# A change to a kernel

A Trainium2 kernel in raw Bass. Each change is traced through the code before it is run; then its result is given, and at the end why.

## The inputs

From the reference program:

~~~python
D_MODEL = 2048
BATCH = 1
SEQ = 512
DEPTH = 1
PLE_DIM = 256
MLA_HEADS = 8
QK_NOPE = 128
QK_ROPE = 64
V_HEAD = 128
Q_LORA = 512
KV_LORA = 256
ROPE_THETA = 10000.0
Q_BLOCK = 128
SGU_GROUPS = 8
SGU_GROUP_DIM = 128
CHUNK = 128
MLA_WIDTH = MLA_HEADS * V_HEAD
SGU_WIDTH = SGU_GROUPS * SGU_GROUP_DIM
MIX_WIDTH = MLA_WIDTH + SGU_WIDTH
OFF_CKV = Q_LORA
OFF_KR = Q_LORA + KV_LORA
OFF_U = OFF_KR + QK_ROPE
OFF_V = OFF_U + SGU_WIDTH
IN_COLS = OFF_V + SGU_WIDTH
PEER_HEADS = 8
PEER_KEYS = 128
PEER_QDIM = 256
PEER_TOPK = 16
N_EXPERTS = PEER_KEYS * PEER_KEYS
EPS = 1e-6
kernel_name = "hymba_mla_sgu_peer_ple_block"
_drawn_inputs = setup_inputs
def setup_inputs(seed: int = 0) -> dict:
    key = jax.random.key(seed)
    ks = iter(jax.random.split(key, 40))
    def nrm(shape, scale):
        return jax.random.normal(next(ks), shape, dtype=jnp.float32) * scale
    def gain(shape):
        return 1.0 + nrm(shape, 0.02)
    L = DEPTH
    x = nrm((BATCH, SEQ, D_MODEL), 1.0)
    p = nrm((DEPTH, BATCH, SEQ, PLE_DIM), 1.0)
    positions = (jax.random.randint(next(ks), (BATCH, 1), 0, 4096, dtype=jnp.int32)
                 + jnp.arange(SEQ, dtype=jnp.int32)[None, :])
    return {
        "x": x,
        "p": p,
        "positions": positions,
        "g_mix": gain((L, D_MODEL)),
        "w_in": nrm((L, D_MODEL, IN_COLS), D_MODEL ** -0.5),
        "g_cq": gain((L, Q_LORA)),
        "w_uq": nrm((L, Q_LORA, MLA_HEADS * (QK_NOPE + QK_ROPE)), Q_LORA ** -0.5),
        "g_ckv": gain((L, KV_LORA)),
        "w_ukv": nrm((L, KV_LORA, MLA_HEADS * (QK_NOPE + V_HEAD)), KV_LORA ** -0.5),
        "g_ln_sgu": gain((L, SGU_GROUPS, SGU_GROUP_DIM)),
        "b_ln_sgu": nrm((L, SGU_GROUPS, SGU_GROUP_DIM), 0.02),
        "w_sgu": nrm((L, SGU_GROUPS, CHUNK, CHUNK), CHUNK ** -0.5),
        "b_sgu": gain((L, SGU_GROUPS, CHUNK)),
        "g_out_attn": gain((L, MLA_WIDTH)),
        "g_out_sgu": gain((L, SGU_WIDTH)),
        "w_out": nrm((L, MIX_WIDTH, D_MODEL), MIX_WIDTH ** -0.5),
        "g_ffn": gain((L, D_MODEL)),
        "w_peer_q": nrm((L, D_MODEL, PEER_HEADS * PEER_QDIM), D_MODEL ** -0.5),
        "peer_k1": nrm((L, PEER_HEADS, PEER_KEYS, PEER_QDIM // 2), (PEER_QDIM // 2) ** -0.5),
        "peer_k2": nrm((L, PEER_HEADS, PEER_KEYS, PEER_QDIM // 2), (PEER_QDIM // 2) ** -0.5),
        "peer_u": nrm((L, N_EXPERTS, D_MODEL), D_MODEL ** -0.5),
        "peer_v": nrm((L, N_EXPERTS, D_MODEL), PEER_HEADS ** -0.5),
        "g_ple": gain((L, D_MODEL)),
        "w_ple_gate": nrm((L, D_MODEL, D_MODEL), D_MODEL ** -0.5),
        "w_ple_proj": nrm((L, PLE_DIM, D_MODEL), PLE_DIM ** -0.5),
        "g_final": gain((D_MODEL,)),
    }
def setup_inputs(seed=0):
    import zlib
    import numpy as np
    out = dict(_drawn_inputs(seed))
    spreads = {}
    factors = {'g_cq': 3.633,
     'g_ckv': 2.765,
     'g_ln_sgu': 23.554,
     'b_ln_sgu': 25.01,
     'b_sgu': 16.718,
     'g_out_attn': 10.805,
     'g_out_sgu': 11.006,
     'g_ffn': 10.756,
     'g_ple': 64.0,
     'g_final': 7.494}
    for name, (base, spread) in spreads.items():
        noise = np.random.default_rng([zlib.crc32(name.encode()), seed]).standard_normal(out[name].shape)
        drawn = base * np.exp(spread * noise) if base else spread * noise
        out[name] = __import__('jax').numpy.asarray(drawn.astype(out[name].dtype))
    for name, factor in factors.items():
        out[name] = (out[name] * factor).astype(out[name].dtype)
    return out
~~~

## The kernel

This version passes the check below. Parts that the changes do not touch are left out, as marked.

~~~python
import math
import concourse.bass as bass
from concourse import mybir
from contextlib import ExitStack, contextmanager
P = 128
T = 512
NT = T // P
D = 2048
KD = D // P
HEADS = 8
ROPE_D = 64
QL, KVL = 512, 256
KQ, KKV = QL // P, KVL // P
SGU_TILES = 8
TOPK = 16
KEYS = 128
EPS = 1e-6
TD = 384
NTD = TD // P
PICKS = HEADS * TOPK
# ... lines 21 to 34 stand in the diff
def two_pi_parts():
    parts, left = [], 2 * PI
    for _ in range(3):
        scale = 2.0 ** (8 - math.frexp(left)[1])
        parts.append(math.floor(left * scale) / scale)
# ... lines 40 to 45 left out
S0 = {}
CUM = {-2: 0, -1: 0}
_n = 0
for _name, _marks in STREAM:
    S0[_name] = _n
    for _m in _marks:
        CUM[_n] = CUM[_n - 1] + _m
# ... lines 53 to 60 left out
class Steps:
    def __init__(self, eng, sem):
        self.eng, self.sem, self.base, self.k = eng, sem, 0, 0
# ... lines 64 to 69 left out
    def loop(self, count, per):
        start = self.base + self.k
        with self.eng.Fori(0, count) as i:
            self.base, self.k = start + i * per, 0
            yield i
            assert self.k == per, (self.k, per)
        self.base, self.k = start + count * per, 0
def trunk_layer(nc, a, stream, out, gates_dram, pre_dram):
    F, R, U32, I32 = mybir.dt.float32, mybir.dt.float32r, mybir.dt.uint32, mybir.dt.int32
# ... lines 79 to 82 left out
    KB = 1024
    def at(name, shape, dt, offset):
        return nc.alloc_sbuf_tensor_at(name, [P] + shape, dt, offset=base + offset)
    H0, A0, RING0, W0, M0, C0 = 0, 32 * KB, 96 * KB, 144 * KB, 176 * KB, 192 * KB
    hT = at("hT", [KD, T], F, H0)
# ... lines 88 to 103 left out
    wL = [at(f"wL{i}", [2048], R, RING0 + (32 + 8 * i) * KB) for i in range(2)]
    mixT = at("mixT", [KD, T], F, W0)
    cqH = at("cqH", [KQ, T], R, W0)
# ... lines 107 to 120 stand in the diff
    projT = at("projT", [KD, T], F, W0 + 16 * KB)
    diag_out = at("diag_out", [NT, P], F, W0)
    sgu_rows = at("sgu_rows", [3, 8, P], F, M0)
    wsT = at("wsT", [8, P], F, M0 + 12 * KB)
    cosT = at("cosT", [T], F, M0 + 4 * KB)
    sinT = at("sinT", [T], F, M0 + 6 * KB)
    krT = at("krT", [T], F, M0 + 8 * KB)
    rstdB = at("rstdB", [T], F, M0 + 10 * KB)
    diag = at("diag", [NT, P], F, M0)
    prob = [at(f"prob{i}", [T], F, M0 + 2 * i * KB) for i in range(2)]
    probT = [at(f"probT{i}", [T], F, M0 + (12 + 2 * i) * KB) for i in range(2)]
# ... lines 132 to 149 stand in the diff
    idx_d = at("idx_d", [NTD, P], U32, C0 + 2 * KB)
    idx_s = at("idx_s", [P], U32, C0 + 2 * KB + 1536)
    pre_in = [at(f"pre_in{i}", [TD], F, C0 + 2 * KB * i) for i in range(2)]
    gate_in = [at(f"gate_in{i}", [TD], F, C0 + 4 * KB + 1536 * i) for i in range(2)]
    ut = [at(f"ut{i}", [TD], F, C0 + 7 * KB + 1536 * i) for i in range(2)]
    ssum = at("ssum", [T], F, C0 + 8 * KB)
    rstd = at("rstd", [T], F, C0 + 10 * KB)
    ident = at("ident", [P], F, C0 + 12 * KB)
# ... lines 158 to 160 left out
    dots = at("dots", [P], F, C0 + 13 * KB)
    pick_w = at("pick_w", [P], F, C0 + 13 * KB + 512)
# ... lines 163 to 169 left out
    rtok = at("rtok", [NT], F, C0 + 14 * KB + 1408)
# ... lines 171 to 173 left out
    with ctx:
        ps = ctx.enter_context(nc.psum_tensor("ps", [P, 8, 512], F))
        def sem(name):
            return ctx.enter_context(nc.semaphore(name))
# ... lines 178 to 188 left out
        act_scaled, act_hi, act_lo = sem("act_scaled"), sem("act_hi"), sem("act_lo")
# ... lines 190 to 199 left out
        h_mixed, a_read = sem("h_mixed"), sem("a_read")
        tok_done, tok_ready, u_scaled, sgu_scaled = sem("tok_done"), sem("tok_ready"), sem("u_scaled"), sem("sgu_scaled")
        chunk_scaled = sem("chunk_scaled")
# ... lines 203 to 209 stand in the diff
        gates_zeroed = [sem(f"gates_zeroed{i}") for i in range(2)]
        gates_added = [sem(f"gates_added{i}") for i in range(2)]
        gates_loaded = [sem(f"gates_loaded{i}") for i in range(2)]
        gelu_done, act_gated, act_whi, act_wlo, h_acc = (
# ... lines 214 to 220 stand in the diff
        sig_done, h_gated = sem("sig_done"), sem("h_gated")
        row_summed, row_mean, row_root, row_diag, row_spread = (
            sem("row_summed"), sem("row_mean"), sem("row_root"), sem("row_diag"), sem("row_spread"))
# ... lines 224 to 230 left out
        _at = 0
# ... lines 232 to 234 left out
        NORMS = {"mix": 0, "cq": 1, "ckv": 2, "sgu": 3, "attn": 4, "ffn": 4, "ple": 5, "final": 6}
        N_SC = {}
        _at = 0
# ... lines 238 to 241 left out
        def _(sp):
            def load(n, src, parity):
                sp.wait_ge(lo_ready, n - 1)
                sp.dma_start(raw[parity][:, :], src).then_inc(raw_loaded[parity], 16)
            sp.dma_start(raw[0][:, 0:1024], stream["v"][0, :, 0:1024]).then_inc(first_loaded, 16)
            sp.dma_start(gains[:, :], a["gains"]).then_inc(gains_loaded, 16)
            for i in range(8):
                sp.dma_start(hT[:, 2 * i:2 * i + 2, :], a["x"][:, 2 * i:2 * i + 2, :]).then_inc(x_loaded[i], 16)
                if i == 0:
                    sp.dma_start(raw[0][:, 1024:2048], stream["v"][0, :, 1024:2048]).then_inc(raw_loaded[0], 16)
                if i == 1:
                    sp.dma_start(raw[1][:, :], stream["v"][1, :, :]).then_inc(raw_loaded[1], 16)
# ... lines 254 to 257 left out
            with sp.Fori(0, 8) as i:
                for j in range(2):
                    load(S0["out"] + 2 * i + j, stream["out"][2 * i + j, :, :], j)
            def load_head(h):
# ... lines 262 to 270 stand in the diff
                for b in range(2):
                    load(nu + ROUTE_U + 2 * i + b, stream["pu"][ROUTE_U + 2 * i + b, :, :], b)
            gates_rows = gates_dram.rearrange("(p c) t -> p c t", c=KEYS)
            def load_chunk(c, b):
                if isinstance(c, int):
                    sp.wait_ge(pre_stored[b], (c - b) * 8 + 16)
                if not (isinstance(c, int) and c < 2):
                    sp.wait_ge(act_wlo, c - 1)
                sp.dma_start(pre_in[b][:, :], pre_dram[c, :, :]).then_inc(pre_loaded[b], 16)
                sp.dma_start(gate_in[b][:, :], gates_rows[:, c, :]).then_inc(gates_loaded[b], 16)
            for c in range(KEYS - GROUP, KEYS):
                load(nu + c, stream["pu"][c, :, :], c % 2)
                if c == KEYS - GROUP:
                    for b in range(2):
                        sp.wait_ge(gates_added[b], 16 * NTD * TOPK * HEADS // 2)
                load_chunk(c - KEYS + GROUP, c % 2)
            def load_values(g, last=False):
                for q in range(GROUP):
# ... lines 289 to 291 left out
                    elif q == 3:
                        sp.wait_ge(tile_done, CUM[S0["pv"] + GROUP * (NGROUPS - 1) - 1])
                        sp.dma_start(pRaw[:, :, :], a["p"]).then_inc(p_loaded, 16)
            load_values(0)
            for b in range(2):
                sp.wait_ge(pre_stored[b], 8 * KEYS)
# ... lines 298 to 305 left out
            for half in range(2):
                t = slice(256 * half, 256 * half + 256)
                for i in range(4):
                    sp.wait_ge(out_ready, 16 * half + 4 * i + 4)
                    sp.dma_start(out[:, 4 * i:4 * i + 4, t], hT[:, 4 * i:4 * i + 4, t]).then_inc(out_stored, 16)
            sp.wait_ge(out_stored, 16 * 8)
        @block.gpsimd
        def _(pool):
# ... lines 314 to 317 left out
            pool.dma_start(sgu_rows[:, :, :, :].rearrange("p a b c -> p (a b c)"),
                           a["rows"].partition_broadcast(P)).then_inc(rows_loaded, 16)
# ... lines 320 to 327 left out
            pool.wait_ge(act_lo, KD)
            pool.wait_ge(sq_ready, KD)
# ... lines 330 to 342 left out
            for b in range(2):
                pool.wait_ge(gates_zeroed[b], 8 * KEYS * TD // 2048)
            pool.wait_ge(rope_ready, 5)
            pool.wait_ge(sgu_ready, 8)
            pool.wait_ge(act_lo, N_SC["sgu"])
# ... lines 348 to 354 stand in the diff
                h, r = divmod(n, NTD * TOPK)
                t, k = divmod(r, TOPK)
                if r == 0:
                    pool.wait_ge(routed, h + 1)
                    if h >= 1:
                        pool.wait_ge(gates_added[(h - 1) % 2], 16 * NTD * TOPK * ((h + 1) // 2))
                c = h * TOPK + k
# ... lines 362 to 385 stand in the diff
            def hi(n, parity, used):
                act.wait_ge(raw_loaded[parity], (n - parity) * 8 + 16)
                if not (isinstance(used, int) and used <= 0):
                    act.wait_ge(tile_done, used)
                A(wH[parity][:, :], raw[parity][:, :], ACT.Copy).then_inc(hi_ready, 1)
            def square(name, k, src):
# ... lines 392 to 394 left out
                A(sq[k0(k) % 2][:, :], src, ACT.Square).then_inc(sq_ready, 1)
            def root(name):
                act.wait_ge(mean_ready, NORMS[name] + 1)
                dst = rstd_of(name)
                A(dst[:, :], dst[:, :], ACT.Sqrt).then_inc(root_ready, 1)
            def row_root_of(n, t):
                act.wait_ge(row_mean, n)
                A(rtok[:, t], rtok[:, t], ACT.Sqrt).then_inc(row_root, 1)
            def split_hi(name, order, dst):
                for j, k in enumerate(order):
                    act.wait_ge(act_scaled, j + 1)
                    A(dst[:, k, :], tmp[j % 2][:, :], ACT.Copy).then_inc(act_hi, 1)
            def gain_hi(name, k):
                A(aH[:, k, :], hT[:, k, :], ACT.Copy, scale=gain(name, k)).then_inc(act_hi, 1)
# ... lines 409 to 411 left out
            A(wH[0][:, 0:1024], raw[0][:, 0:1024], ACT.Copy).then_inc(first_hi, 1)
            act.wait_ge(gains_loaded, 16)
            for k in range(KD):
# ... lines 415 to 417 left out
                if k == 0:
                    act.wait_ge(raw_loaded[0], 16)
                    A(wH[0][:, 1024:2048], raw[0][:, 1024:2048], ACT.Copy).then_inc(hi_ready, 1)
# ... lines 421 to 423 left out
                if k == 5:
# ... lines 425 to 427 left out
                    A(causalR[:, :], rstd[:, 0:P], ACT.Copy).then_inc(consts_ready, 1)
            hi(2, 0, CUM[0])
            root("mix")
            for cb in range(2):
                for n in range(max(2, S0["v"] + 4 * cb), S0["v"] + 4 * cb + 4):
                    hi(n + 1, (n + 1) % 2, CUM[n - 1])
                if cb == 0:
                    act.wait_ge(tok_ready, 1)
                for tt in range(NT):
                    act.wait_ge(tile_done, 7 * cb + 4 + tt)
                    A(vtok[:, tt, cb * 512:cb * 512 + 512], ps[:, tt, :], ACT.Gelu_apprx_tanh,
                      scale=rtok[:, tt:tt + 1]).then_inc(v_gelu, 1)
# ... lines 440 to 495 left out
            for n in range(ITEMS + 3):
                if n == 6:
                    hi(S0["out"] + 1, 1, CUM[S0["out"] - 1])
                if n < ITEMS:
# ... lines 500 to 503 left out
                    A(prob[n % 2][:, 0:w], ps[:, n % 3, 0:w], ACT.Exp, bias=nbias[:, n:n + 1], scale=SCALE,
                      accum_out=rsum[:, n:n + 1]).then_inc(exp_done, 1)
                m = n - 2
                if 0 <= m < ITEMS:
# ... lines 508 to 511 left out
                    A(probT[m % 2][:, 0:w], ps[:, 3 + m % 2, 0:w], ACT.Copy).then_inc(pt_copied, 1)
# ... lines 513 to 521 left out
            for g in range(SGU_TILES):
                A(aH[:, 8 + g, :], mixT[:, 8 + g, :], ACT.Copy).then_inc(act_hi, 1)
                if g == 0:
                    act.wait_ge(o_copied, HEADS)
# ... lines 526 to 529 left out
            def mixed_square(i, j):
                act.wait_ge(h_mixed, 2 * i + j + 1)
                act.wait_ge(sq_added, N_SQ["ffn"] - 1 + 2 * i + j)
                A(sq[j][:, :], hT[:, 2 * i + j, :], ACT.Square).then_inc(sq_ready, 1)
# ... lines 534 to 548 left out
            def gelu(uc, b):
                act.wait_ge(chunk_scaled, uc + 1)
                A(ut[b][:, :], ut[b][:, :], ACT.Gelu_apprx_tanh).then_inc(gelu_done, 1)
            def store_chunk(uc, b):
                act.wait_ge(gelu_done, uc + 1)
                act.dma_start(pre_dram[uc, :, :], ut[b][:, :]).then_inc(pre_stored[b], 16)
# ... lines 555 to 559 left out
            HS = 2 + HEAD_U
            def head(h, b, i, m, first=False):
                n = S0["head"] + HS * h
                at_n = lambda j: CUM[m + j] + 2 * HS * i
# ... lines 564 to 569 stand in the diff
                A(pqT[b][:, 0, :], ps[:, 0, :], ACT.Copy).then_inc(pq_copied, 1)
                hi(n + 2, 0, at_n(0))
                if not first:
                    store_chunk(HEAD_U * h - 1, 1)
                    gate_exps(h - 1)
                act.wait_ge(tile_done, at_n(1))
                A(pqT[b][:, 1, :], ps[:, 1, :], ACT.Copy).then_inc(pq_copied, 1)
# ... lines 577 to 582 left out
            act.wait_ge(tok_ready, 2)
# ... lines 584 to 587 left out
            nu = S0["pu"] - ROUTE_U
            def u_beat(c, b, m, i):
                hi(nu + c + 1, 1 - b, CUM[m - 1] + 2 * i)
                gelu(c - 1, 1 - b)
                store_chunk(c - 1, 1 - b)
            def weight_hi(c, j, b, src):
                act.wait_ge(act_gated, c + 1)
# ... lines 595 to 609 stand in the diff
                hi(nv + GROUP * g + q + 1, (q + 1) % 2, CUM[m + q - 1] + 4 * GROUP * i)
                if isinstance(g, int) and (g, q) == (0, 0):
                    gelu(KEYS - 1, 1)
                    store_chunk(KEYS - 1, 1)
                if not tail:
# ... lines 615 to 623 stand in the diff
                        v_beat(2 * i + 1 + b, q, 1 - b, nv + GROUP * (1 + b), i)
            g = NGROUPS - 1
            for q in range(GROUP):
                v_beat(g, q, 1, nv + GROUP * g, 0, tail=True)
                if q == 0:
                    for r in range(4):
                        act.wait_ge(back_done, r + 1)
                        A(hT[:, 4 * r:4 * r + 4, TD:T], ps[:, BACK[r], :].rearrange("p (a b) -> p a b", a=4),
                          ACT.Copy).then_inc(back_copied, 1)
                    act.wait_ge(back_copied, 4)
                if q == 5:
                    act.wait_ge(p_loaded, 16)
                    A(pH[:, :, :], pRaw[:, :, :], ACT.Copy).then_inc(p_hi, 1)
# ... lines 637 to 640 left out
            act.wait_ge(h_acc, 16 * g + KD)
            square("ple", KD - 1, hT[:, KD - 1, :])
            gain_hi("ple", KD - 1)
            for s in range(2):
# ... lines 645 to 648 left out
                for m in range(8):
                    act.wait_ge(tile_done, CUM[n - 1] + m + 1)
                    A(projT[:, 8 * s + m, :], ps[:, 2 + m % 4, :], ACT.Copy).then_inc(proj_copied, 1)
            def gate_tile(i, j):
# ... lines 653 to 656 left out
                A(tmp[j][:, :], tmp[j][:, :], ACT.Sigmoid).then_inc(sig_done, 1)
                act.wait_ge(h_gated, 2 * i + j + 1)
                act.wait_ge(sq_added, N_SQ["final"] - 1 + 2 * i + j)
                A(sq[j][:, :], hT[:, 2 * i + j, :], ACT.Square).then_inc(sq_ready, 1)
# ... lines 661 to 667 left out
            for half in range(2):
                t = slice(256 * half, 256 * half + 256)
                for j in range(2):
                    n = 14 + 2 * half + j
                    act.wait_ge(g_scaled, n + 1)
                    A(tmp[j][:, t], tmp[j][:, t], ACT.Sigmoid).then_inc(sig_done, 1)
                    act.wait_ge(h_gated, n + 1)
                    act.wait_ge(sq_added, N_SQ["final"] - 1 + n)
                    A(sq[j][:, t], hT[:, 14 + j, t], ACT.Square).then_inc(sq_ready, 1)
                row_root_of(2 + half, slice(2 * half, 2 * half + 2))
        @block.vector
        def _(dve):
# ... lines 680 to 683 left out
            def lo(n, parity):
                dve.wait_ge(hi_ready, n + 1)
                V.tensor_tensor(wL[parity][:, :], raw[parity][:, :], wH[parity][:, :].bitcast(F), ALU.subtract).then_inc(lo_ready, 1)
# ... lines 687 to 704 left out
            def row_inverse(n, t, diag=diag):
# ... lines 706 to 708 left out
                count = t.stop - t.start
# ... lines 710 to 733 left out
            def token_rms(n, bank):
                dve.wait_ge(tok_done, n)
                V.tensor_copy(rtok[:, :], ps[:, bank, 0:NT]).then_inc(tok_ready, 1)
# ... lines 737 to 871 left out
            for g in range(SGU_TILES):
                V.scalar_tensor_tensor(mixT[:, 8 + g, :], mixT[:, 8 + g, :], gain("sgu", g), rstdB[:, :],
                                       ALU.mult, ALU.mult).then_inc(sgu_scaled, 1)
            lo(S0["out"], 0)
            ITEMS = HEADS * NT
            for n in range(ITEMS + 1):
                if n == 8:
                    lo(S0["out"] + 1, 1)
                if n < ITEMS:
# ... lines 881 to 884 left out
                    V.tensor_scalar(nbias[:, n:n + 1], smax[:, n:n + 1], -SCALE, None, ALU.mult).then_inc(nbias_ready, 1)
                if n >= 1:
# ... lines 887 to 891 left out
                    V.tensor_scalar(prob[m % 2][:, 0:w], prob[m % 2][:, 0:w], rinv[:, m:m + 1], None, ALU.mult).then_inc(p_ready, 1)
# ... lines 893 to 898 left out
            def sgu_lo(g):
                dve.wait_ge(act_hi, N_SC["sgu"] + g + 1)
                V.tensor_tensor(aL[:, 8 + g, :], mixT[:, 8 + g, :], aH[:, 8 + g, :].bitcast(F), ALU.subtract).then_inc(act_lo, 1)
# ... lines 902 to 914 left out
            def residual(i, j, split=True):
# ... lines 916 to 918 left out
                V.tensor_tensor(hT[:, 2 * i + j, :], hT[:, 2 * i + j, :], ps[:, j, :], ALU.add).then_inc(h_mixed, 1)
# ... lines 920 to 928 left out
            add_square("ffn", 14)
            lo(S0["out"] + 16, 0)
            for k in range(KD - 1):
                gain_lo("ffn", k)
# ... lines 933 to 939 stand in the diff
                st.settle()
                dve.wait_ge(ps_done, 2 * h + s + 1)
                hold()
                for t in range(NT):
                    st.did(V.max(top[:, s, t, 0:8], unit(b, s, t)))
# ... lines 945 to 955 left out
            def key_indices(h, s):
                st.settle()
                hold()
                for t in range(NT):
                    ins = V.max_index(top_at[:, s, t, 8:16], top[:, s, t, 8:16], rest[:, s * NT + t, :])
                    if (s, t) == (1, NT - 1):
                        ins.then_inc(tops_done, 1)
                    else:
                        st.did(ins)
            def pair_sums(h):
# ... lines 966 to 969 left out
                dve.wait_ge(tops_done, h + 1)
# ... lines 971 to 1012 left out
            def route_head(h):
# ... lines 1014 to 1025 left out
                V.tensor_tensor(gates_r[:, :, bass.ts(h, TOPK)], gate_e[:, :, :],
                                gate_inv[:, :].unsqueeze(2).to_broadcast([P, NT, TOPK]), ALU.mult).then_inc(routed, 1)
                dve.wait_ge(routed, h + 1)
            def scale_chunk(uc, b, tiles):
                dve.wait_ge(tile_done, tiles)
# ... lines 1031 to 1075 stand in the diff
            index_of(0)
# ... lines 1077 to 1098 stand in the diff
                V.tensor_tensor(pre_in[b][:, :], pre_in[b][:, :], gate_in[b][:, :], ALU.mult).then_inc(act_gated, 1)
            def weight_lo(c, j, b, src):
                dve.wait_ge(act_whi, c + 1)
                V.tensor_tensor(actL[b][:, j, :], src[:, :], actH[b][:, j, :].bitcast(F), ALU.subtract).then_inc(act_wlo, 1)
            def accumulate(k, tiles):
# ... lines 1104 to 1127 stand in the diff
            def v_begin(g, q, m, i):
                if q == 1:
                    accumulate(1, CUM[m] + 4 * GROUP * i)
                else:
                    accumulate((2 * q - 1) % 16, CUM[m + q - 1] + 4 * GROUP * i)
            def v_low(g, q):
                lo(nv + GROUP * g + q + 1, (q + 1) % 2)
            def v_end(g, q, b, m, i):
                c = GROUP * (g + 1) + q
                apply_gates(c, q % 2)
                if q == 0 and not (isinstance(g, int) and g == 0):
                    dve.wait_ge(h_acc, 16 * g)
# ... lines 1140 to 1171 stand in the diff
                gain_lo("ple", k)
            for q in range(GROUP):
                m = nv + GROUP * g + q
                accumulate((2 * q - 1) % 16, CUM[m - 1])
                lo(m + 1, (q + 1) % 2)
# ... lines 1177 to 1192 left out
            def gated(i, j, first=False):
# ... lines 1194 to 1200 left out
                V.tensor_tensor(tmp[j][:, :], ps[:, j, :], rstd[:, :], ALU.mult).then_inc(g_scaled, 1)
# ... lines 1202 to 1204 left out
                V.tensor_tensor(hT[:, m, :], hT[:, m, :], tmp[j][:, :], ALU.add).then_inc(h_gated, 1)
# ... lines 1206 to 1213 left out
            def half_scaled(half, j):
# ... lines 1215 to 1217 left out
                V.tensor_tensor(tmp[j][:, t], ps[:, 2 * half + j, t], rstd[:, t], ALU.mult).then_inc(g_scaled, 1)
            def half_gated(half, j):
# ... lines 1220 to 1224 left out
                V.tensor_tensor(hT[:, 14 + j, t], hT[:, 14 + j, t], tmp[j][:, t], ALU.add).then_inc(h_gated, 1)
# ... lines 1226 to 1259 left out
        def _(pe):
            mm = nc.tensor.matmul
# ... lines 1262 to 1265 left out
            def norm_sum(name, bank):
                pe.wait_ge(sq_added, N_SQ[name] + {"cq": 4, "ckv": 2, "sgu": 8, "attn": 8}.get(name, 16))
                mm(ps[:, bank, :], ones[:, :], ssum[:, :], start=True, stop=True).then_inc(sum_done, 1)
# ... lines 1269 to 1277 left out
            def token_rms(n, bank):
                pe.wait_ge(rstd_ready, n)
                for t in range(NT):
                    ins = mm(ps[:, bank, t:t + 1], rstd[:, t * P:(t + 1) * P], ident[:, 0:1], start=True, stop=True)
                ins.then_inc(tok_done, 1)
# ... lines 1283 to 1399 left out
            pe.wait_ge(mean_ready, NORMS["sgu"] + 1)
            ITEMS = HEADS * NT
            for n in range(ITEMS + 3):
                if n < ITEMS:
# ... lines 1404 to 1412 left out
                    mm(ps[:, n % 3, t], identR[:, :], causalR[:, :], start=False, stop=True).then_inc(score_done, 1)
# ... lines 1414 to 1437 left out
            for i, j in order:
                k = OUT_ORDER[i]
                w = slice(k * P, (k + 1) * P)
                if j == 0:
                    pe.wait_ge(act_lo, N_SC["sgu"] + i + 1)
# ... lines 1443 to 1454 left out
            tile(S0["out"] + 14, 0, 0)
            pe.wait_ge(h_mixed, 14)
            tile(S0["out"] + 15, 1, 1, after=lambda ins, j: ins.then_inc(a_read, 1))
# ... lines 1458 to 1472 stand in the diff
                    pe.wait_ge(chunk_scaled, uc - 1)
                tile(n, parity, 6 + j % 2, t=slice(0, TD))
            HS = 2 + HEAD_U
            def head_slots(h, b, first=False):
                n = S0["head"] + HS * h
                for s in range(2):
                    if first:
                        pe.wait_ge(h_mixed, 15 + s)
# ... lines 1481 to 1488 stand in the diff
                for s in range(1, HEAD_U):
                    u_slot(n + 2 + s, s % 2, HEAD_U * h + s, s, first=first and s == 1)
            head_slots(0, 0, first=True)
            head_slots(1, 1)
            with pe.Fori(1, HEADS // 2) as i:
# ... lines 1494 to 1506 stand in the diff
                    u_slot(nu + c, b, c, b)
            def v_slot(n, parity, g, q, b, first=False):
                pe.wait_ge(lo_ready, n + 1)
                if q == 0:
                    pe.wait_ge(act_wlo, GROUP * (g + 1))
                for m in range(2):
# ... lines 1513 to 1519 stand in the diff
                    for c in range(GROUP):
                        w = slice(c * WIDE + m * P, c * WIDE + (m + 1) * P)
                        ins = three(ps[:, 2 + k % 4, 0:TD], wH[parity][:, w], wL[parity][:, w], actH[b][:, c, :], actL[b][:, c, :],
                                    c == 0, c == GROUP - 1)
                    ins.then_inc(tile_done, 1)
            nv = S0["pv"]
# ... lines 1526 to 1532 left out
            pe.wait_ge(pick_done, 2 * PICKS)
            pe.wait_ge(chunk_scaled, KEYS)
# ... lines 1535 to 1541 left out
            for s in range(2):
                n = S0["proj"] + s
                pe.wait_ge(lo_ready, n + 1)
                for m in range(8):
                    if s == 0 and m < 4:
                        pe.wait_ge(h_acc, 16 * NGROUPS - 3 + m)
# ... lines 1548 to 1555 left out
            pe.wait_ge(act_lo, N_SC["ple"] + KD)
# ... lines 1557 to 1643 left out
~~~

## The check

Each version is built for the chip and then run in the instruction-level simulator with its race detector on. The run must end, and the outputs must be finite and agree with the reference within bounds. A version can fail by a data race, a semaphore race, a deadlock, NaN or inf, wrong values, a read of memory that it has not written, or a refusal by the build. The simulator fills memory that was never written with NaN and refuses most reads of bytes that still belong to an earlier tile.

## Change 1, to the kernel above

~~~diff
--- before.py
+++ after.py
@@ -21,14 +21,27 @@
 GROUP = 8
 NGROUPS = KEYS // GROUP
 BACK = [0, 1, 6, 7]
+FORTH = [2, 3, 6, 7]
 WIDE = 2048 // GROUP
-HEAD_U = 4
+HEAD_U = 6
 ROUTE_U = HEAD_U * HEADS
+HEAD_DOTS = 5
+EARLY = HEAD_DOTS * (HEADS - 1)
 FIRST_DOT = ROUTE_U + 2
-LOOP_DOTS = PICKS
-DOT_PAIRS = PICKS // 3
-GROUP_PICKS = 9
-HEADS_FIRST = 5
+LAST_DOT = KEYS - GROUP - 2
+def dot_at(c):
+    return EARLY + (min(max(c, FIRST_DOT), LAST_DOT) - FIRST_DOT) * (PICKS - EARLY) // (LAST_DOT - FIRST_DOT)
+def add_at(g, q):
+    first = 6
+    if g == 0:
+        return max(0, q - 2)
+    return first + (GROUP * (g - 1) + q) * (PICKS - first) // (GROUP * (NGROUPS - 2))
+ROW_AT, ROW_USED, ROW_TURN = [], [], []
+for _j in range(2 * PICKS):
+    _at = _j % 2 if _j < EARLY else _j % 4 + (4 if _j >= PICKS else 0)
+    ROW_USED.append(max([j for j in range(_j) if ROW_AT[j] == _at], default=-1))
+    ROW_TURN.append(1 + ROW_AT.count(_at))
+    ROW_AT.append(_at)
 SCALE = float(128 + ROPE_D) ** -0.5
 PI = math.pi
 PI_BELOW = 3.1415925
@@ -107,14 +120,14 @@
     cqL = at("cqL", [KQ, T], R, W0 + 8 * KB)
     rstdL = at("rstdL", [T], F, W0)
     pqT = [at(f"pqT{i}", [2, T], F, W0 + 4 * KB * i) for i in range(2)]
-    keys = at("keys", [HEADS, 2, KEYS], F, W0 + 8 * KB)
+    keys = [at(f"keys{i}", [2, KEYS], F, M0 + (12 + i) * KB) for i in range(2)]
     ACT_AT = [W0, W0 + 24 * KB]
     actH = [at(f"actH{i}", [GROUP, TD], R, ACT_AT[i]) for i in range(2)]
     actL = [at(f"actL{i}", [GROUP, TD], R, ACT_AT[i] + 12 * KB) for i in range(2)]
-    rows_u = [at(f"rows_u{i}", [D], F, W0 + (24 + 8 * i) * KB) for i in range(3)]
-    rows_v = [at(f"rows_v{i}", [D], F, A0 + 8 * i * KB) for i in range(3)]
+    rows = [at(f"rows{i}", [D], F, W0 + (16 + 8 * i) * KB) for i in range(4)] + \
+           [at(f"rows{4 + i}", [D], F, A0 + 8 * i * KB) for i in range(4)]
     gain_row = at("gain_row", [D], F, W0 + 24 * KB)
-    a_tok = at("a_tok", [KD, T], F, A0 + 32 * KB)
+    a_tok = at("a_tok", [KD, P], F, W0 + 8 * KB)
     pRaw = at("pRaw", [2, T], F, W0)
     pH = at("pH", [2, T], R, W0 + 4 * KB)
     pL = at("pL", [2, T], R, W0 + 8 * KB)
@@ -132,18 +145,18 @@
     rest = at("rest", [8, KEYS], F, M0)
     match = at("match", [NT, TOPK, TOPK], F, M0)
     cand = at("cand", [NT, 256], F, M0 + 4 * KB)
-    cand_rest = at("cand_rest", [NT, 256], F, M0 + 8 * KB)
-    top = at("top", [2, NT, TOPK], F, M0 + 12 * KB)
-    top_at = at("top_at", [2, NT, TOPK], U32, M0 + 12 * KB + 512)
-    top_atf = at("top_atf", [2, NT, TOPK], F, M0 + 13 * KB)
-    best = at("best", [NT, TOPK], F, M0 + 13 * KB + 512)
-    best_at = at("best_at", [NT, TOPK], U32, M0 + 13 * KB + 768)
-    best_k = at("best_k", [2, NT, TOPK], U32, M0 + 14 * KB)
-    best_kf = at("best_kf", [2, NT, TOPK], F, M0 + 14 * KB + 512)
-    gate_e = at("gate_e", [NT, TOPK], F, M0 + 15 * KB)
-    gate_sum = at("gate_sum", [NT], F, M0 + 15 * KB + 256)
-    gate_inv = at("gate_inv", [NT], F, M0 + 15 * KB + 288)
-    one_of = at("one_of", [2, NT, TOPK], F, M0 + 15 * KB + 320)
+    cand_rest = at("cand_rest", [NT, 256], F, M0)
+    top = at("top", [2, NT, TOPK], F, M0 + 8 * KB)
+    top_at = at("top_at", [2, NT, TOPK], U32, M0 + 8 * KB + 512)
+    top_atf = at("top_atf", [2, NT, TOPK], F, M0 + 9 * KB)
+    best = at("best", [NT, TOPK], F, M0 + 9 * KB + 512)
+    best_at = at("best_at", [NT, TOPK], U32, M0 + 9 * KB + 768)
+    best_k = at("best_k", [2, NT, TOPK], U32, M0 + 10 * KB)
+    best_kf = at("best_kf", [2, NT, TOPK], F, M0 + 10 * KB + 512)
+    gate_e = at("gate_e", [NT, TOPK], F, M0 + 11 * KB)
+    gate_sum = at("gate_sum", [NT], F, M0 + 11 * KB + 256)
+    gate_inv = at("gate_inv", [NT], F, M0 + 11 * KB + 288)
+    one_of = at("one_of", [2, NT, TOPK], F, M0 + 11 * KB + 320)
     tmp = [at(f"tmp{i}", [T], F, C0 + 2 * KB * i) for i in range(2)]
     sq = [at(f"sq{i}", [T], F, C0 + (4 + 2 * i) * KB) for i in range(2)]
     gates_r = at("gates_r", [NT, P], F, C0)
@@ -203,7 +216,7 @@
         pre_stored = [sem(f"pre_stored{i}") for i in range(2)]
         pre_loaded = [sem(f"pre_loaded{i}") for i in range(2)]
         g_scaled = sem("g_scaled")
-        keys_loaded = sem("keys_loaded")
+        keys_loaded = [sem(f"keys_loaded{i}") for i in range(2)]
         pq_copied, ps_done, tops_done, gate_sub, gate_exp, routed = (
             sem("pq_copied"), sem("ps_done"), sem("tops_done"), sem("gate_sub"), sem("gate_exp"), sem("routed"))
         zeros_set = sem("zeros_set")
@@ -214,7 +227,7 @@
             sem("gelu_done"), sem("act_gated"), sem("act_whi"), sem("act_wlo"), sem("h_acc"))
         gain_row_loaded, tok_done_h, tok_copied, a_tok_ready = (
             sem("gain_row_loaded"), sem("tok_done_h"), sem("tok_copied"), sem("a_tok_ready"))
-        row_landed = [sem(f"row_landed{i}") for i in range(3)]
+        row_landed = [sem(f"row_landed{i}") for i in range(8)]
         pick_done, dots_gelu, pick_weighed = sem("pick_done"), sem("dots_gelu"), sem("pick_weighed")
         back_done, back_copied = sem("back_done"), sem("back_copied")
         p_loaded, p_hi, p_lo, proj_copied = sem("p_loaded"), sem("p_hi"), sem("p_lo"), sem("proj_copied")
@@ -262,9 +275,14 @@
                 n = S0["head"] + (2 + HEAD_U) * h
                 for s in range(2):
                     load(n + s, stream["pq"][2 * h + s, :, :], s)
+                if h >= 2:
+                    sp.wait_ge(ps_done, 2 * h - 2)
+                else:
+                    sp.wait_ge(act_lo, N_SC["ffn"])
+                sp.dma_start(keys[h % 2][:, :, :], a["keys"][:, h, :, :]).then_inc(keys_loaded[h % 2], 16)
                 for s in range(HEAD_U):
                     load(n + 2 + s, stream["pu"][HEAD_U * h + s, :, :], s % 2)
-            with sp.Fori(0, HEADS) as h:
+            for h in range(HEADS):
                 load_head(h)
             nu = S0["pu"] - ROUTE_U
             with sp.Fori(0, (KEYS - GROUP - ROUTE_U) // 2) as i:
@@ -348,7 +366,6 @@
             for i in range(4):
                 pool.dma_start(hT[:, 4 * i:4 * i + 4, :], a["x"][:, 4 * i:4 * i + 4, :]).then_inc(x_again, 16)
             pool.wait_ge(act_lo, N_SC["ffn"])
-            pool.dma_start(keys[:, :, :, :], a["keys"]).then_inc(keys_loaded, 16)
             pool.dma_start(gain_row[:, :], a["ffn_row"].partition_broadcast(P)).then_inc(gain_row_loaded, 16)
             gates_flat = gates_dram.rearrange("e (t o) -> (e t) o", o=1)
             def add_gates(n):
@@ -362,24 +379,25 @@
                 pool.indirect_dma_start(
                     out=gates_flat, out_offset=bass.IndirectOffsetOnAxis(ap=idx_d[:, t, c:c + 1], axis=0),
                     in_=gates_r[:, t, c:c + 1], in_offset=None, compute_op=ALU.add).then_inc(gates_added[h % 2], 16)
-            added = HEADS_FIRST * NTD * TOPK
-            for n in range(added):
-                add_gates(n)
+            added = 0
             pool.wait_ge(a_tok_ready, 1)
             for j in range(2 * PICKS):
-                if j >= 3:
-                    pool.wait_ge(pick_done, j - 2)
-                if j == LOOP_DOTS:
+                if j < PICKS and j % TOPK == 0:
+                    pool.wait_ge(routed, j // TOPK + 1)
+                if j == EARLY:
+                    pool.wait_ge(routed, HEADS)
+                if j == PICKS:
                     pool.wait_ge(tile_done, CUM[S0["pv"] - 1])
-                rows = (rows_u if j < LOOP_DOTS else rows_v)[j % 3]
-                table = a["u_rows"] if j < PICKS else a["v_rows"]
+                if ROW_USED[j] >= 0:
+                    pool.wait_ge(pick_done, ROW_USED[j] + 1)
                 c = j % PICKS
                 pool.indirect_dma_start(
-                    out=rows[:, :], out_offset=None, in_=table,
-                    in_offset=bass.IndirectOffsetOnAxis(ap=idx_s[:, c:c + 1], axis=0)).then_inc(row_landed[j % 3], 16)
-                for n in range(added, min(added + (1 if j % 3 == 2 else 2), HEADS * NTD * TOPK)):
-                    add_gates(n)
-                    added = n + 1
+                    out=rows[ROW_AT[j]][:, :], out_offset=None, in_=a["u_rows"] if j < PICKS else a["v_rows"],
+                    in_offset=bass.IndirectOffsetOnAxis(ap=idx_s[:, c:c + 1], axis=0)).then_inc(row_landed[ROW_AT[j]], 16)
+                if j >= 1:
+                    for n in range(added, min(added + (7 if j <= EARLY else 2 - (j % 3 == 2)), HEADS * NTD * TOPK)):
+                        add_gates(n)
+                        added = n + 1
         @block.scalar
         def _(act):
             A = nc.scalar.activation
@@ -564,6 +582,10 @@
                 hi(n + 1, 1, at_n(-1))
                 if first:
                     root("ffn")
+                    for r in range(4):
+                        act.wait_ge(tok_done_h, r + 1)
+                        A(hT[:, 4 * r:4 * r + 4, TD:T], ps[:, FORTH[r], :].rearrange("p (a b) -> p a b", a=4),
+                          ACT.Copy).then_inc(tok_copied, 1)
                 else:
                     gelu(HEAD_U * h - 1, 1)
                 act.wait_ge(tile_done, at_n(0))
@@ -595,15 +617,15 @@
                 A(actH[b][:, j, :], src[:, :], ACT.Copy).then_inc(act_whi, 1)
             u_beat(ROUTE_U, 0, nu + ROUTE_U, 0)
             gate_exps(HEADS - 1)
-            for r in range(4):
-                act.wait_ge(tok_done_h, r + 1)
-                A(hT[:, 4 * r:4 * r + 4, TD:T], ps[:, r, :].rearrange("p (a b) -> p a b", a=4), ACT.Copy).then_inc(tok_copied, 1)
             u_beat(ROUTE_U + 1, 1, nu + ROUTE_U + 1, 0)
             with act.Fori(0, (KEYS - GROUP - FIRST_DOT) // 2) as i:
                 for b in range(2):
                     u_beat(FIRST_DOT + 2 * i + b, b, nu + FIRST_DOT + b, i)
             for c in range(KEYS - GROUP, KEYS):
                 u_beat(c, c % 2, nu + c, 0)
+                if c == KEYS - 4:
+                    act.wait_ge(pick_done, PICKS)
+                    A(dots[:, :], dots[:, :], ACT.Gelu_apprx_tanh).then_inc(dots_gelu, 1)
                 weight_hi(c - KEYS + GROUP, c - KEYS + GROUP, 0, pre_in[c % 2])
             nv = S0["pv"]
             def v_beat(g, q, b, m, i, tail=False):
@@ -615,9 +637,6 @@
                     weight_hi(GROUP * (g + 1) + q, q, 1 - b, pre_in[q % 2])
             for q in range(GROUP):
                 v_beat(0, q, 0, nv, 0)
-                if q == GROUP - 2:
-                    act.wait_ge(pick_done, PICKS)
-                    A(dots[:, :], dots[:, :], ACT.Gelu_apprx_tanh).then_inc(dots_gelu, 1)
             for i in range((NGROUPS - 2) // 2):
                 for b in range(2):
                     for q in range(GROUP):
@@ -933,7 +952,6 @@
             residual(7, 1, split=False)
             add_square("ffn", 15)
             gain_lo("ffn", KD - 1)
-            HEAD_STEPS = 78
             def unit(b, s, t):
                 return ps[:, 2 + 2 * b + s, t * P:(t + 1) * P]
             def key_maxima(h, b, s):
@@ -1031,45 +1049,79 @@
                 if not (isinstance(uc, int) and uc < 2):
                     dve.wait_ge(pre_stored[b], (uc - b) * 8)
                 V.tensor_tensor(ut[b][:, :], ps[:, 6 + b, 0:TD], rstd[:, 0:TD], ALU.mult).then_inc(chunk_scaled, 1)
+            def dot(j):
+                dve.wait_ge(row_landed[ROW_AT[j]], 16 * ROW_TURN[j])
+                r3 = rows[ROW_AT[j]][:, :].rearrange("p (a b) -> p a b", a=KD)
+                V.scalar_tensor_tensor(r3, r3, 1.0, a_tok[:, :, :], ALU.mult, ALU.mult,
+                                       accum_out=dots[:, j:j + 1]).then_inc(pick_done, 1)
+            def add_row(c):
+                j = PICKS + c
+                dve.wait_ge(row_landed[ROW_AT[j]], 16 * ROW_TURN[j])
+                dve.wait_ge(pick_done, j)
+                V.scalar_tensor_tensor(hT[:, :, TD:T], rows[ROW_AT[j]][:, :].rearrange("p (a b) -> p a b", a=KD),
+                                       pick_w[:, c:c + 1], hT[:, :, TD:T], ALU.mult, ALU.add).then_inc(pick_done, 1)
             HS = 2 + HEAD_U
-            def retrieve(h, b, i, m, first=False):
+            def retrieve(h, b, first=False):
                 n = S0["head"] + HS * h
                 uc = HEAD_U * h
-                at_n = lambda j: CUM[m + j] + 2 * HS * i
+                j0 = HEAD_DOTS * (h - 1)
                 if not first:
-                    scale_chunk(uc - 1, 1, at_n(-1))
+                    scale_chunk(uc - 1, 1, CUM[n - 1])
                 lo(n + 1, 1)
                 if first:
                     inverse_root("ffn", D, 4)
                 else:
                     index_of(0)
+                    if h >= 2:
+                        dot(j0)
                 lo(n + 2, 0)
                 if first:
                     token_rms(2, 5)
+                    dve.wait_ge(tok_ready, 2)
+                    dve.wait_ge(gain_row_loaded, 16)
+                    dve.wait_ge(tok_copied, 4)
+                    V.scalar_tensor_tensor(a_tok[:, :, :], hT[:, :, TD:T], rtok[:, NTD:NTD + 1],
+                                           gain_row[:, :].rearrange("p (a b) -> p a b", a=KD),
+                                           ALU.mult, ALU.mult).then_inc(a_tok_ready, 1)
+                    dve.wait_ge(a_tok_ready, 1)
                 else:
                     route_head(h - 1)
+                    if h >= 2:
+                        dot(j0 + 1)
                 key_maxima(h, b, 0)
                 lo(n + 3, 1)
                 key_more(h, b, 0)
-                scale_chunk(uc, 0, at_n(2))
+                scale_chunk(uc, 0, CUM[n + 2])
                 key_maxima(h, b, 1)
                 lo(n + 4, 0)
                 key_more(h, b, 1)
+                scale_chunk(uc + 1, 1, CUM[n + 3])
                 key_indices(h, 0)
-                scale_chunk(uc + 1, 1, at_n(3))
+                lo(n + 5, 1)
                 key_indices(h, 1)
                 pair_sums(h)
-                lo(n + 5, 1)
+                scale_chunk(uc + 2, 0, CUM[n + 4])
+                lo(n + 6, 0)
                 pair_maxima(h)
-                scale_chunk(uc + 2, 0, at_n(4))
+                if h == 1:
+                    dot(j0)
+                scale_chunk(uc + 3, 1, CUM[n + 5])
+                lo(n + 7, 1)
                 pair_more(h)
-                lo(n + 6, 0)
+                if h == 1:
+                    dot(j0 + 1)
+                if not first:
+                    dot(j0 + 2)
+                scale_chunk(uc + 4, 0, CUM[n + 6])
+                if not first:
+                    dot(j0 + 3)
+                lo(n + 8, 0)
                 pair_indices(h)
-            retrieve(0, 0, 0, S0["head"], first=True)
-            retrieve(1, 1, 0, S0["head"] + HS)
-            with st.loop(HEADS // 2 - 1, 2 * HEAD_STEPS) as i:
-                for b in range(2):
-                    retrieve(2 * i + 2 + b, b, i, S0["head"] + HS * (2 + b))
+                if not first:
+                    dot(j0 + 4)
+            retrieve(0, 0, first=True)
+            for h in range(1, HEADS):
+                retrieve(h, h % 2)
             nu, nv = S0["pu"] - ROUTE_U, S0["pv"]
             scale_chunk(ROUTE_U - 1, 1, CUM[nu + ROUTE_U - 1])
             lo(nu + ROUTE_U + 1, 1)
@@ -1077,22 +1129,6 @@
             scale_chunk(ROUTE_U, 0, CUM[nu + ROUTE_U])
             lo(nu + ROUTE_U + 2, 0)
             route_head(HEADS - 1)
-            dve.wait_ge(gain_row_loaded, 16)
-            dve.wait_ge(tok_copied, 4)
-            V.scalar_tensor_tensor(a_tok[:, :, TD:T], hT[:, :, TD:T], rtok[:, NTD:NTD + 1],
-                                   gain_row[:, :].rearrange("p (a b) -> p a b", a=KD), ALU.mult, ALU.mult).then_inc(a_tok_ready, 1)
-            dve.wait_ge(a_tok_ready, 1)
-            def dot(j, buf, landed):
-                dve.wait_ge(row_landed[buf], landed)
-                rows = (rows_u if not isinstance(j, int) or j < LOOP_DOTS else rows_v)[buf]
-                r3 = rows[:, :].rearrange("p (a b) -> p a b", a=KD)
-                V.scalar_tensor_tensor(r3, r3, 1.0, a_tok[:, :, TD:T], ALU.mult, ALU.mult,
-                                       accum_out=dots[:, bass.ds(j, 1)]).then_inc(pick_done, 1)
-            def add_row(j, c, buf, landed):
-                dve.wait_ge(row_landed[buf], landed)
-                dve.wait_ge(pick_done, j)
-                V.scalar_tensor_tensor(hT[:, :, TD:T], rows_v[buf][:, :].rearrange("p (a b) -> p a b", a=KD),
-                                       pick_w[:, bass.ds(c, 1)], hT[:, :, TD:T], ALU.mult, ALU.add).then_inc(pick_done, 1)
             def apply_gates(c, b):
                 dve.wait_ge(pre_loaded[b], (c - b) * 8 + 16)
                 dve.wait_ge(gates_loaded[b], (c - b) * 8 + 16)
@@ -1104,24 +1140,14 @@
                 dve.wait_ge(tile_done, tiles)
                 h = hT[:, k, 0:TD]
                 V.tensor_tensor(h, h, ps[:, 2 + k % 4, 0:TD], ALU.add).then_inc(h_acc, 1)
-            def u_beat(c, b, m, i, r, landed):
-                scale_chunk(c - 1, 1 - b, CUM[m - 1] + 2 * i)
-                if b == 0:
-                    dot(r, 0, landed)
-                    lo(nu + c + 1, 1)
-                    dot(r + 1, 1, landed)
-                else:
-                    dot(r + 2, 2, landed)
-                    lo(nu + c + 1, 0)
-            with dve.Fori(0, DOT_PAIRS) as i:
-                for b in range(2):
-                    u_beat(FIRST_DOT + 2 * i + b, b, nu + FIRST_DOT + b, i, 3 * i, 16 * i + 16)
-            for c in range(FIRST_DOT + 2 * DOT_PAIRS, KEYS):
+            for c in range(FIRST_DOT, KEYS):
                 scale_chunk(c - 1, (c - 1) % 2, CUM[nu + c - 1])
-                j = 3 * DOT_PAIRS + c - FIRST_DOT - 2 * DOT_PAIRS
-                if j < PICKS:
-                    dot(j, j % 3, 16 * (j // 3) + 16)
-                lo(nu + c + 1, (c + 1) % 2)
+                for j in range(dot_at(c), dot_at(c + 1)):
+                    if j == dot_at(c) + 1:
+                        lo(nu + c + 1, (c + 1) % 2)
+                    dot(j)
+                if dot_at(c + 1) - dot_at(c) < 2:
+                    lo(nu + c + 1, (c + 1) % 2)
                 if c >= KEYS - GROUP:
                     apply_gates(c - KEYS + GROUP, c % 2)
                     weight_lo(c - KEYS + GROUP, c - KEYS + GROUP, 0, pre_in[c % 2])
@@ -1140,32 +1166,21 @@
                 accumulate(2 * q, CUM[m + q - 1] + 4 * GROUP * i + 1)
                 weight_lo(c, q, 1 - b, pre_in[q % 2])
             scale_chunk(KEYS - 1, 1, CUM[nu + KEYS - 1])
-            for q in range(GROUP):
-                if q >= 1:
-                    v_begin(0, q, nv, 0)
-                if q < GROUP - 1:
-                    v_low(0, q)
-                else:
-                    dve.wait_ge(dots_gelu, 1)
-                    V.tensor_tensor(pick_w[:, :], dots[:, :], gates_r[:, NTD, :], ALU.mult).then_inc(pick_weighed, 1)
-                    dve.wait_ge(pick_weighed, 1)
-                    add_row(PICKS, 0, PICKS % 3, 16 * (PICKS // 3) + 16)
-                    v_low(0, q)
-                    add_row(PICKS + 1, 1, (PICKS + 1) % 3, 16 * ((PICKS + 1) // 3) + 16)
-                v_end(0, q, 0, nv, 0)
-            def next_row(i, b, r):
-                j0 = PICKS + 2 + GROUP_PICKS * b + r
-                j = j0 + 2 * GROUP_PICKS * i
-                add_row(j, j - PICKS, j0 % 3, 16 * (j0 // 3) + 16 + 16 * (2 * GROUP_PICKS // 3) * i)
-            for i in range((NGROUPS - 2) // 2):
-                for b in range(2):
-                    for q in range(GROUP):
-                        v_begin(2 * i + 1 + b, q, nv + GROUP * (1 + b), i)
-                        next_row(i, b, q if q < 4 else q + 1)
-                        v_low(2 * i + 1 + b, q)
-                        if q == 3:
-                            next_row(i, b, 4)
-                        v_end(2 * i + 1 + b, q, 1 - b, nv + GROUP * (1 + b), i)
+            dve.wait_ge(dots_gelu, 1)
+            V.tensor_tensor(pick_w[:, :], dots[:, :], gates_r[:, NTD, :], ALU.mult).then_inc(pick_weighed, 1)
+            dve.wait_ge(pick_weighed, 1)
+            for g in range(NGROUPS - 1):
+                m = nv + GROUP * g
+                for q in range(GROUP):
+                    if (g, q) != (0, 0):
+                        v_begin(g, q, m, 0)
+                    for c in range(add_at(g, q), add_at(g, q + 1)):
+                        if c == add_at(g, q) + 1:
+                            v_low(g, q)
+                        add_row(c)
+                    if add_at(g, q + 1) - add_at(g, q) < 2:
+                        v_low(g, q)
+                    v_end(g, q, g % 2, m, 0)
             g = NGROUPS - 1
             def square_split(k):
                 add_square("ple", k, first=k == 0)
@@ -1458,15 +1473,16 @@
             def scores(h, b, s):
                 pe.wait_ge(pq_copied, 2 * h + s + 1)
                 if s == 0:
+                    pe.wait_ge(keys_loaded[b], (h - b) * 8 + 16)
                     if isinstance(h, int) and h == 0:
-                        pe.wait_ge(keys_loaded, 16)
+                        pe.wait_ge(tok_copied, 4)
                     elif isinstance(h, int) and h == 1:
                         pe.wait_ge(tok_ready, 2)
                     else:
                         pe.wait_ge(tops_done, h - 1)
                 for t in range(NT):
                     ts = slice(t * P, (t + 1) * P)
-                    ins = mm(ps[:, 2 + 2 * b + s, ts], pqT[b][:, s, ts], keys[:, h, s, :], start=True, stop=True)
+                    ins = mm(ps[:, 2 + 2 * b + s, ts], pqT[b][:, s, ts], keys[b][:, s, :], start=True, stop=True)
                 ins.then_inc(ps_done, 1)
             def u_slot(n, parity, uc, j, first=False):
                 if not first:
@@ -1481,8 +1497,15 @@
                     else:
                         pe.wait_ge(pq_copied, 2 * h + s - 1)
                     tile(n + s, s, s, waits=N_SC["ffn"] if first and s == 0 else None)
-                    if first:
-                        norm_sum("ffn", 4) if s == 0 else token_rms(NORMS["ffn"] + 1, 5)
+                    if first and s == 0:
+                        norm_sum("ffn", 4)
+                        for k in range(KD):
+                            ins = nc.tensor.transpose(ps[:, FORTH[k // 4], (k % 4) * P:(k % 4 + 1) * P], hT[:, k, TD:T],
+                                                      ident[:, :])
+                            if k % 4 == 3:
+                                ins.then_inc(tok_done_h, 1)
+                    elif first:
+                        token_rms(NORMS["ffn"] + 1, 5)
                 scores(h, b, 0)
                 u_slot(n + 2, 0, HEAD_U * h, 0, first=first)
                 scores(h, b, 1)
@@ -1494,13 +1517,6 @@
                 for b in range(2):
                     head_slots(2 * i + b, b)
             nu = S0["pu"] - ROUTE_U
-            pe.wait_ge(tops_done, HEADS - 1)
-            for k in range(KD):
-                if k == 0:
-                    pe.wait_ge(pq_copied, 2 * HEADS)
-                ins = nc.tensor.transpose(ps[:, k // 4, (k % 4) * P:(k % 4 + 1) * P], hT[:, k, TD:T], ident[:, :])
-                if k % 4 == 3:
-                    ins.then_inc(tok_done_h, 1)
             with pe.Fori(0, (KEYS - ROUTE_U) // 2) as i:
                 for b in range(2):
                     c = ROUTE_U + 2 * i + b
@@ -1513,7 +1529,6 @@
                     k = 2 * q + m
                     if first and k < 4:
                         if k == 0:
-                            pe.wait_ge(tok_copied, 4)
                             pe.wait_ge(tops_done, HEADS)
                     else:
                         pe.wait_ge(h_acc, 16 * g + k - 3)
~~~

### Trace

1. The hunks, in order.
- Constants: `HEAD_U` 4→6, `ROUTE_U`=48, `HEAD_DOTS`=5, `EARLY`=35, `FIRST_DOT`=50, `LAST_DOT`=118, and the tables `ROW_AT/ROW_USED/ROW_TURN`.
- SBUF: `keys` becomes two 1 KiB buffers at M0+12/13 KB. `rows` becomes four at W0+16..48 KB and four at A0..32 KB. `a_tok` moves to W0+8 KB, `cand_rest` to M0, and `top`..`one_of` down 4 KB.
- Semaphores: `keys_loaded` ×2, `row_landed` ×8.
- SP: keys load per head, Python loop over heads.
- Pool: one loop mixing row gathers with gate adds.
- ACT: token transposes are copied in head 0, and the dots Gelu moves to c=124.
- DVE: dots in `retrieve` and at c=50..117, `add_row` over groups 0..14, loops unrolled.
- PE: transposes into banks 2, 3, 6, 7 in head 0, and removed waits.

2. Tables. `_j<35` gives buffers 0/1. `_j=35` gives 3, 36→0 (last used by 34), 37→1 (33), 38→2 (unused). From `_j=128` the buffers are 4..7. Each gather waits `pick_done >= ROW_USED+1`, so each buffer has one DMA in flight on its own semaphore, and `16*ROW_TURN` is exact. `dot_at(50)`=35 and `dot_at(118)`=35+68*93//68=128, at most 2 per beat. `add_at(0,8)`=6=`add_at(1,0)`, and `add_at(14,8)`=6+112*122//112=128. Both tables end at 128 picks and each slot issues its `lo` once.

3. Head stream. HS=8. `retrieve` issues `lo(n+1)`..`lo(n+8)`, n+8 being the next head's first slot, and scales uc..uc+4 at `CUM[n+2]`..`CUM[n+6]`; uc+5 falls to the next head's `CUM[n-1]`. Parities alternate. Trip counts are (120-48)/2=36, (120-50)/2=35 and (128-48)/2=40. The STREAM line is left out.

4. Do rows 2/3 (M0..M0+16 KB) overwrite routing scratch? Their first use is j=35/38, after `pool.wait_ge(routed, HEADS)`. The final `routed` increment follows the last reads of `gate_e` and the indices. PE's reads of `keys` precede `ps_done` and so `routed`. Rows 0/1 (W0+16..32) touch neither `pqT` (W0..8) nor `a_tok` (W0+8..16). `gain_row` shares rows1, but Pool waits `a_tok_ready` first.

5. Does `keys` land on live bytes? M0+12..14 held `wsT` and `probT`. Heads 0/1 wait `act_lo >= N_SC["ffn"]`, after attention is consumed. Head h>=2 waits `ps_done >= 2h-2`, the second score of head h-2. PE waits `(h-b)*8+16`: 16, 32, 48, 64 per buffer. `one_of` ends at M0+11 KB+832, below.

6. Does `cand_rest` at M0 hit `rest` or `match`? `rest` is last read by `key_indices`, before the pair steps. `match` by name serves `index_of`, which runs after `pair_indices`. Parts of these bodies are left out; the printed call order puts these uses one after another, but the waits between them stand partly in the left-out lines.

7. Head-0 transposes. PE runs `tile(n, 0, 0)` with `waits=N_SC["ffn"]` and `norm_sum`, then transposes `hT[:, k, TD:T]`. Both `gain_lo` and the squares have therefore read the old hT before ACT overwrites it on `tok_done_h`. Bank 2 is next used by `scores(0,0,0)`, which waits `tok_copied >= 4`, and bank 3 by `scores(0,0,1)`, later on PE. Bank 6's first `u_slot` follows on PE, and bank 7 later. Banks 4/5 are written by head 1 after `tok_ready >= 2`. Removing `tok_copied` from `v_slot` loses nothing; `tops_done >= HEADS` still guards banks 2..5. DVE's `a_tok` waits `tok_ready`, `gain_row_loaded` and `tok_copied`.

8. Can head 0 lock? ACT does root, then the copies; PE's transposes need only `lo(n)` and ffn splits already made. DVE's `inverse_root` needs root, issued before the copies. DVE's `lo(n+2)` needs ACT's `hi(n+2)`, after tile n and the copies; neither needs `lo(n+2)`. PE's `token_rms` needs tile n+1, served by `lo(n+1)`. Clean.

9. Can Pool and DVE lock? Adds issued through j total 7j. n=48 at j=7 waits `routed` 2; DVE reaches `route_head(1)` in head 2 after `dot(5)`, whose row left at j=5. n=96 at j=14 waits `routed` 3; DVE needs row 10. n=144 at j=21 needs `routed` 4 and row 15; n=192 at j=28 needs `routed` 5 and row 20. At j=35 `routed` 8 is awaited; DVE's heads need rows only to 34. `dot(0)` comes after `route_head(0)`, and j=0 waits `routed` 1. No cycle.

10. SP waits for all 384 adds at c=120. 245 go by j=35 and the other 139, at five per three gathers, by about j=119. Those gathers need only dots made in beats up to 117, for which DVE needs no `pre_in`. The wait clears, and it also protects `gates_r`/`idx_d` from `pre_in`. `gates_r[:, NTD, :]` at C0+1536 lies past `pre_in[0]`, and `idx_s` at C0+3584 past `pre_in[1]`, so both survive into the v phase.

11. Activation buffers. `actH[0]` slot 5 (7.5..9 KB) reaches `a_tok`; ACT waits `pick_done >= PICKS` at c=124, before even slot 4. `actL[0]` slots cover `a_tok` and rows0, written by DVE itself after its dots. Does that need more? `weight_lo` waits `act_whi`, which follows `act_gated` from a DVE instruction later than all dots; the Trainium skill's VectorE page says a held instruction waits for every earlier one, while its PSUM page calls the VectorE queue strict FIFO. The chain therefore closes the overwrite. `actH[1]/actL[1]` come later still.

12. V phase. Rows 4..7 sit in aH; j=128 waits `tile_done >= CUM[S0["pv"]-1]`, after every u tile. `add_row(0)` sits at g=0, q=2, after those tiles. Each add waits `pick_done >= j`, which orders its read-modify-write of hT. `g % 2` matches the old 0, 1-b pattern. All 128 adds end in group 14, and PE's back transposes wait `2*PICKS`. `pick_w` waits `dots_gelu`, which ACT raises in u beat 124 once dots end at beat 117.

13. Weighing: the riskiest new access is ACT's copy into `hT[..., TD:T]` in head 0, closed by the tile wait on all ffn splits ahead of `tok_done_h`. Next is row 35 over routing scratch, closed by `routed >= HEADS`. No printed line opens a fault; the residual risk is in left-out lines (STREAM, ACT's head tail, `hold`). The forecast is a pass.

Verdict before the run: it passes the check (chance of passing: 80 in 100).

### Result

The version passed the check. It also gave the right result on a Trainium2 chip.

## Why change 1 passed

A near version failed with a data race:

~~~text
RaceCondition: Single-core race (core 0)
READ(rtok_151) without proper synchronization with prior op WRITE(rtok_151) which is DVE instruction #523, but this READ is only synchronized with DVE instructions through #521.
Prior Instruction I-6603 : DVE TensorCopy wait:S[tok_done]>=2 out=[dt.float32@rtok_151_set:[[4, 128], [1, 4]]] in=[dt.float32@ps_set+2560:[[4096, 128], [1, 4]]]  update:S[tok_ready]++1
[cut]
~~~

From that version to this one:

~~~diff
--- before.py
+++ after.py
@@ -278,5 +278,7 @@
                 if h >= 2:
                     sp.wait_ge(ps_done, 2 * h - 2)
-                    sp.dma_start(keys[h % 2][:, :, :], a["keys"][:, h, :, :]).then_inc(keys_loaded[h % 2], 16)
+                else:
+                    sp.wait_ge(act_lo, N_SC["ffn"])
+                sp.dma_start(keys[h % 2][:, :, :], a["keys"][:, h, :, :]).then_inc(keys_loaded[h % 2], 16)
                 for s in range(HEAD_U):
                     load(n + 2 + s, stream["pu"][HEAD_U * h + s, :, :], s % 2)
@@ -365,6 +367,4 @@
                 pool.dma_start(hT[:, 4 * i:4 * i + 4, :], a["x"][:, 4 * i:4 * i + 4, :]).then_inc(x_again, 16)
             pool.wait_ge(act_lo, N_SC["ffn"])
-            for h in range(2):
-                pool.dma_start(keys[h][:, :, :], a["keys"][:, h, :, :]).then_inc(keys_loaded[h], 16)
             pool.dma_start(gain_row[:, :], a["ffn_row"].partition_broadcast(P)).then_inc(gain_row_loaded, 16)
             gates_flat = gates_dram.rearrange("e (t o) -> (e t) o", o=1)
@@ -1078,4 +1078,5 @@
                 if first:
                     token_rms(2, 5)
+                    dve.wait_ge(tok_ready, 2)
                     dve.wait_ge(gain_row_loaded, 16)
                     dve.wait_ge(tok_copied, 4)
@@ -1180,5 +1181,5 @@
                     if add_at(g, q + 1) - add_at(g, q) < 2:
                         v_low(g, q)
-                    v_end(g, q, (g + 0) % 2, m, 0)
+                    v_end(g, q, g % 2, m, 0)
             g = NGROUPS - 1
             def square_split(k):
~~~

The closest call is the per-partition scalar `rtok[:, NTD:NTD + 1]`, which the `a_tok` instruction reads. Its writer is the DVE copy in `token_rms(2, 5)`, which ends with `.then_inc(tok_ready, 1)`. The change moves the reader to a few waits behind that writer on the same engine. The added `dve.wait_ge(tok_ready, 2)` holds it until the copy has completed.

The near version lacks that wait. Its message names `rtok_151`, the writer as DVE #523 (I-6603, `wait:S[tok_done]>=2`, `tok_ready` increment) and a read covered only through #521. The printed part does not name the reader, but the only wait that the passing version adds on DVE, on the copy's own `tok_ready`, stands ahead of the `a_tok` instruction, which reads `rtok`. The other differences move the first two `keys` loads from Pool to SP and rewrite `(g + 0) % 2` as `g % 2`; none of them touches `rtok`. `gain_row_loaded` and `tok_copied >= 4` say nothing about the copy. The rule comes from the message and from the skill's VectorE page, which measured a same-engine pointer scalar read stale without a semaphore on trn2. The near version on a chip: not run.

In the old kernel the reader stood after `route_head(HEADS - 1)`. PE's head-1 `scores` waited `tok_ready >= 2`, and DVE later waited on `ps_done`, so the copy was already ordered.

Elsewhere, rows 2 and 3 over the routing scratch are held by `pool.wait_ge(routed, HEADS)`, and the transposed hT slices by `tok_done_h` and `tok_copied`.

The trace in hindsight. The forecast was right. Step 7 covered the deciding place: "DVE's `a_tok` waits `tok_ready`, `gain_row_loaded` and `tok_copied`". It did not say that the first of these guards a same-engine read, and step 13 ranked the hT copy as riskiest instead. The recounts hold: 245 adds by j=35, 139 left, 35 and 128 as the dot bounds, 128 row adds, `one_of` ending at M0+11 KB+832. Step 11 leaned on queue order and on the held rule without showing that the instruction is held. Steps 3, 6, 8 and 12 rest partly on left-out lines (STREAM, the pair helpers, ACT's head lines, the `aH` offset). The pass settles their doubts for the simulator; the right chip result agrees.

To carry over. When a DVE instruction that reads a [P,1] scalar is moved close behind the DVE instruction that writes it, check for a wait on the writer's own semaphore, since a distant cross-engine wait may have ordered the pair before.
